# A change to a kernel

A Trainium2 kernel in Tile. Each change is traced through the code before it is run; then its result is given, and at the end why.

## The inputs

From the reference program:

~~~python
D_MODEL = 1024
BATCH = 1
SEQ = 1024
DEPTH = 1
CTX_LEN = 256
GRID_W = 64
EPS = 1e-6
N_MOD = 9
D_FF = 2816
DN_HEADS = 4
DN_DK = 128
DN_DV = 128
DN_WIDTH = DN_HEADS * DN_DV
DN_CONV = 5
DN_CHUNK = 64
AT_HEADS = 4
AT_KV_HEADS = 2
AT_GROUP = AT_HEADS // AT_KV_HEADS
AT_HD = 128
AT_WIDTH = AT_HEADS * AT_HD
ATT_SCALE = AT_HD ** -0.5
Q_BLOCK = 128
ROPE_AXIS_DIM = AT_HD // 2
ROPE_THETA = 10000.0
D_MIX = DN_WIDTH + AT_WIDTH
LEN_DN_QKV = 3 * DN_WIDTH
LEN_DN_Z = DN_WIDTH
LEN_DN_B = 2 * DN_HEADS
LEN_DN_A = 2 * DN_HEADS
LEN_AT_Q = AT_WIDTH
LEN_AT_K = AT_KV_HEADS * AT_HD
LEN_AT_V = AT_KV_HEADS * AT_HD
OFF_DN_QKV = 0
OFF_DN_Z = OFF_DN_QKV + LEN_DN_QKV
OFF_DN_B = OFF_DN_Z + LEN_DN_Z
OFF_DN_A = OFF_DN_B + LEN_DN_B
OFF_AT_Q = OFF_DN_A + LEN_DN_A
OFF_AT_K = OFF_AT_Q + LEN_AT_Q
OFF_AT_V = OFF_AT_K + LEN_AT_K
P_IN = OFF_AT_V + LEN_AT_V
kernel_name = "hybrid_deltanet_gqa_macaron_prefix_block"
_drawn_inputs = setup_inputs
def setup_inputs(seed: int = 0) -> dict:
    key = jax.random.key(seed)
    ks = jax.random.split(key, 24)
    f32 = jnp.float32
    def nrm(k, shape, scale):
        return jax.random.normal(k, shape, f32) * scale
    def gain(k, shape):
        return 1.0 + 0.02 * jax.random.normal(k, shape, f32)
    dt = jnp.exp(jax.random.uniform(ks[14], (DEPTH, 2, DN_HEADS), f32, np.log(1e-3), np.log(1e-1)))
    return {
        "x": nrm(ks[0], (BATCH, SEQ, D_MODEL), 1.0),
        "c": nrm(ks[1], (BATCH, D_MODEL), 1.0),
        "ctx": nrm(ks[2], (BATCH, CTX_LEN, D_MODEL), 1.0),
        "c_ctx": nrm(ks[3], (D_MODEL,), 1.0),
        "w_mod": nrm(ks[4], (DEPTH, D_MODEL, N_MOD * D_MODEL), D_MODEL ** -0.5),
        "b_mod": nrm(ks[5], (DEPTH, N_MOD * D_MODEL), 0.01),
        "g_ffn1": gain(ks[6], (DEPTH, D_MODEL)),
        "ffn1_w1": nrm(ks[7], (DEPTH, D_MODEL, D_FF), D_MODEL ** -0.5),
        "ffn1_w3": nrm(ks[8], (DEPTH, D_MODEL, D_FF), D_MODEL ** -0.5),
        "ffn1_w2": nrm(ks[9], (DEPTH, D_FF, D_MODEL), D_FF ** -0.5),
        "g_mix": gain(ks[10], (DEPTH, D_MODEL)),
        "w_in": nrm(ks[11], (DEPTH, D_MODEL, P_IN), D_MODEL ** -0.5),
        "dn_conv": nrm(ks[12], (DEPTH, DN_CONV, LEN_DN_QKV), DN_CONV ** -0.5),
        "dn_a_log": jnp.log(jax.random.uniform(ks[13], (DEPTH, 2, DN_HEADS), f32, 1.0, 16.0)),
        "dn_dt_bias": dt + jnp.log(-jnp.expm1(-dt)),
        "dn_norm": gain(ks[15], (DEPTH, DN_DV)),
        "q_norm": gain(ks[16], (DEPTH, AT_HD)),
        "k_norm": gain(ks[17], (DEPTH, AT_HD)),
        "w_out": nrm(ks[18], (DEPTH, D_MIX, D_MODEL), D_MIX ** -0.5),
        "g_ffn2": gain(ks[19], (DEPTH, D_MODEL)),
        "ffn2_w1": nrm(ks[20], (DEPTH, D_MODEL, D_FF), D_MODEL ** -0.5),
        "ffn2_w3": nrm(ks[21], (DEPTH, D_MODEL, D_FF), D_MODEL ** -0.5),
        "ffn2_w2": nrm(ks[22], (DEPTH, D_FF, D_MODEL), D_FF ** -0.5),
        "g_final": gain(ks[23], (D_MODEL,)),
    }
def setup_inputs(seed=0):
    import zlib
    import numpy as np
    out = dict(_drawn_inputs(seed))
    spreads = {}
    factors = {'ctx': 3.027,
     'b_mod': 4.144,
     'g_ffn1': 6.461,
     'g_mix': 6.722,
     'dn_norm': 8.0,
     'q_norm': 8.0,
     'k_norm': 8.0,
     'g_ffn2': 7.595,
     'g_final': 2.878}
    for name, (base, spread) in spreads.items():
        noise = np.random.default_rng([zlib.crc32(name.encode()), seed]).standard_normal(out[name].shape)
        drawn = base * np.exp(spread * noise) if base else spread * noise
        out[name] = __import__('jax').numpy.asarray(drawn.astype(out[name].dtype))
    for name, factor in factors.items():
        out[name] = (out[name] * factor).astype(out[name].dtype)
    return out
~~~

## The kernel

This version passes the check below. Parts that the changes do not touch are left out, as marked.

~~~python
import math
from contextlib import ExitStack
import numpy as np
import concourse.bass as bass
import concourse.tile as tile
from concourse import mybir
from concourse._compat import with_exitstack
F32 = mybir.dt.float32
F32R = mybir.dt.float32r
I32 = mybir.dt.int32
AF = mybir.ActivationFunctionType
ALU = mybir.AluOpType
AX = mybir.AxisListType
PSUM = bass.MemoryType.PSUM
DRAM = bass.MemoryType.DRAM
P = 128
D = 1024
KT = 8
T = 1024
# ... lines 20 to 25 left out
def block_kernel(ctx: ExitStack, tc: tile.TileContext, A):
    nc = tc.nc
    def open_pool(name, bufs=1, side=None, space=None):
        kw = {"reuse_waits": "tile"}
        if side:
            kw["side"] = side
        if space is not None:
            kw["space"] = space
        es = ExitStack()
        pool = es.enter_context(tc.tile_pool(name=name, bufs=bufs, **kw))
        return pool, es
    def act(out, in_, func, **kw):
        return nc.scalar.activation(out, in_, func, **kw)
    def tt(out, a, b, op, eng=None):
        return (eng or nc.vector).tensor_tensor(out=out, in0=a, in1=b, op=op)
    def stt(out, a, s, b, op0, op1):
        return nc.vector.scalar_tensor_tensor(out=out, in0=a, scalar=s, in1=b, op0=op0, op1=op1)
    def mm(out, l, r, start=True, stop=True):
        nc.tensor.matmul(out, l, r, start=start, stop=stop)
    def mm_split(out, terms):
        n = 3 * len(terms)
        i = 0
        for wh, wl, xh, xl in terms:
            for l, r in ((wh, xh), (wl, xh), (wh, xl)):
                mm(out, l, r, start=i == 0, stop=i == n - 1)
                i += 1
    const, _ = open_pool("const")
    ctx.push(_)
    dr, es_dr = open_pool("dr", space=DRAM)
    ctx.push(es_dr)
    x_in, x_sp, x_sp2 = (dr.tile([P, KT, T], F32, name=nm) for nm in ("x_in", "x_sp", "x_sp2"))
# ... lines 57 to 63 stand in the diff
    xx_d = [dr.tile([64 * n, 1024], F32, name=f"xx_d{i}") for i, n in enumerate((4, 4, 2))]
    z_d = [dr.tile([P, 512], F32, name=f"z_d{c}") for c in range(8)]
    aq_d = [dr.tile([P, 512], F32, name=f"aq_d{c}") for c in range(8)]
    ak_d = dr.tile([10, P, 256], F32, name="ak_d")
    av_d = dr.tile([10, P, 256], F32, name="av_d")
    pool_h, es_h = open_pool("h")
    pool_hb, es_hb = open_pool("hb")
    wp, es_w = open_pool("w")
    pad, _ = open_pool("pad", side="right")
    ctx.push(_)
    pad.tile([P, 56], F32, name="pad")
    hcp, es_hc = open_pool("hc", side="right")
    pool_x, es_x = open_pool("xl", side="right")
    pool_xc, es_xc = open_pool("xc", side="right")
    sp, es_s = open_pool("scr", side="right")
    gpl, es_gl = open_pool("gl", side="right")
    w2p, es_w2p = open_pool("w2p", side="right")
    ps, es_ps = open_pool("ps", space=PSUM)
    def pst(tag, name=None):
        return ps.tile([P, 512], F32, tag=tag, name=name or f"ps{tag}", bufs={"A": 3, "Y": 4, "D": 1}[tag])
    def scr(name="s"):
        return sp.tile([P, 512], F32, tag="s", name=name, bufs=4)
    wbufs = {"raw": 2, "hi": 4, "lo": 4}
    ident = const.tile([P, P], F32, name="ident")
    nc.scalar.dma_start(ident, A["masks"][0])
    xl = pool_x.tile([P, KT, T], F32, name="xl")
    xc = pool_xc.tile([P, KT, TC], F32, name="xc")
    ones = const.tile([P, P], F32, name="ones")
    nc.vector.memset(ones, 1.0)
    eps_c = const.tile([P, 1], F32, name="eps_c")
    nc.vector.memset(eps_c, EPS)
    def turn_in(xt, dst, t):
        for hf in range(2):
# ... lines 97 to 101 left out
            if hf == 0:
                act(o, i, AF.Copy)
# ... lines 104 to 108 left out
    cxt = [wp.tile([P, 1024], F32, tag="raw", name="xt", bufs=2) for _ in range(2)]
# ... lines 110 to 165 left out
    def mod_vec(q, bs):
        acc = {b: wp.tile([P, 512], F32, tag="macc", name="macc", bufs=2) for b in bs}
        for k in range(KT):
            wr = yield
            for b in bs:
# ... lines 171 to 173 left out
                else:
                    stt(acc[b], wr, c_, acc[b], ALU.mult, ALU.add)
        yield
# ... lines 177 to 183 left out
    def mod_run(qs, ahead=2, home=lambda: const.tile([P, 512], F32, tag="wm", name="wv", bufs=3)):
# ... lines 185 to 194 left out
        yield
        for i, (q, bs, k) in enumerate(todo_):
            if k == 0:
                if i:
                    next(gen, 0)
                gen = mod_vec(q, bs)
                next(gen)
            gen.send(got[i])
            fetch()
            yield
        next(gen, 0)
        yield
    def mod(b, j):
        return mods[:, b, j * 8 : j * 8 + 8]
    def gain_of(name, b, j, g):
        t = const.tile([P, 8], F32, name=name)
        stt(t, mod(b, j), 1.0, col1(g), ALU.add, ALU.mult)
# ... lines 212 to 216 left out
    def split_w(raw, spare=False, pool=None):
        pool = pool or wp
        hi = pool.tile(list(raw.shape), F32R, tag="hi", name="whi", bufs=wbufs["hi"] if pool is wp else 2)
        lo = pool.tile(list(raw.shape), F32R, tag="lo", name="wlo", bufs=wbufs["lo"] if pool is wp else 2)
        act(hi, raw, AF.Copy)
        tt(lo, raw, hi.bitcast(F32), ALU.subtract, nc.gpsimd if spare else None)
        return hi, lo
    def raw_cols(w, c0):
        raw = wp.tile([P, 2, 4, 256], F32, tag="raw", name="wr", bufs=wbufs["raw"])
        for hf in range(2):
            nc.sync.dma_start(raw[:, hf], w[hf * 512 : hf * 512 + 512, c0 : c0 + 256].rearrange("(k p) n -> p k n", p=P))
        return raw
    def split_cols(raw, spare=False):
        out = [split_w(raw[:, hf], spare) for hf in range(2)]
# ... lines 231 to 233 left out
    def raw_rows(w, r0, tag="raw"):
        raw = wp.tile([P, 2, 1024], F32, tag=tag, name="wr", bufs=2)
        for f in range(2):
            nc.sync.dma_start(raw[:, f], w[r0 + f * P : r0 + f * P + P, :])
        return raw
    def split_rows(raw, pool=None):
        return [split_w(raw[:, f], False, pool) for f in range(2)]
# ... lines 241 to 243 left out
    def adv(gen, n):
        for _ in range(n):
            next(gen, 0)
    def run(gen):
        for _ in gen:
            pass
    def split_copy(hi_, lo_, src, eng=None):
        act(hi_, src, AF.Copy)
        tt(lo_, src, hi_.bitcast(F32), ALU.subtract, eng)
    class Pair:
        def __init__(self, lay, kq, loads, order=ORD):
            self.lay, self.kq, self.loads, self.order = lay, kq, loads, order
        def load(self):
            self.raw = []
            for ld in self.loads:
                raw = self.lay.raw([P, 2, self.kq, 256])
                for j in range(2):
                    nc.sync.dma_start(raw[:, j], ld(j))
                self.raw.append(raw)
        def sums(self):
            q = lambda u, j, o: self.raw[u][:, j, :, o * P : o * P + P]
# ... lines 265 to 281 left out
    class Early(Pair):
        def load(self):
            raw = self.lay.raw([P, 2, 2, 4, P])
            for u, ld in enumerate(self.loads):
                for j in range(2):
                    nc.sync.dma_start(raw[:, u, j], ld(j)[:, :, 0:P])
            self.src = [{1: raw[:, u, 0], 2: raw[:, u, 1]} for u in range(2)]
        def sums(self):
            pass
    class HalfStep:
        def __init__(self, nm, w1, w3, w2, ahead, lay, spill):
# ... lines 293 to 301 left out
            self.gd = {(c, r): dr.tile([P, 512], F32, name=f"gd{nm}{c}_{r}") for c in range(NF2) for r in (ORD if c < NF2 - 1 else (1, 2, 3, 4))}
            self.p1d = {(c, u): dr.tile([P, 512], F32, name=f"p1d{nm}{c}_{u}") for c in ahead for u in range(2)}
# ... lines 304 to 306 left out
        def weight_stream(self, pairs):
# ... lines 308 to 311 left out
            yield
            for i, pr in enumerate(pairs):
                pr.sums()
                pr.w = {}
                for r in pr.order:
# ... lines 317 to 320 left out
                    elif n <= i + 1 < len(pairs) and r == (2 if i < n else 4):
                        pairs[i + 1].load()
                    yield
        def products(self, pr, ops, post, then=lambda u, r: None):
            banks = [{}, {}]
            for r in pr.order:
                next(self.stream, 0)
                hi, lo = pr.w[r]
                key = {1: "X", 6: "X", 5: "X", 3: "X", 7: "V", 4: "V", 2: "Y"}[r]
                for u in range(2):
                    new = key not in banks[u]
                    if new:
                        banks[u][key] = pst("w")
                    i = 0
                    for k in range(pr.kq):
                        xh, xlo = op_slices(ops[r], k)
                        for l, r_ in ((hi, xh), (lo, xh), (hi, xlo)):
                            nc.tensor.matmul(banks[u][key], l[:, u, k, :], r_, start=new and i == 0, stop=i == 3 * pr.kq - 1, skip_group_check=True)
# ... lines 339 to 347 left out
        def squares(self, d, t0, n):
# ... lines 349 to 357 left out
            act(xd, xd, AF.Copy, scale=self.a[:, d : d + 1])
        def normed(self, t0, n, fine=False):
# ... lines 360 to 362 left out
            act(rb, pn, AF.Ln, scale=1.0 / D, bias=eps_c)
            act(rb, rb, AF.Exp, scale=-0.5)
            yield
# ... lines 366 to 373 left out
            def shifted(r, k, src, c):
                h_, l_ = part(r, k)
                act(h_, src, AF.Identity, bias=c)
                stt(l_, src, c, h_.bitcast(F32), ALU.add, ALU.subtract)
            pool = None if fine else nc.gpsimd
            if t0 == 0:
                for o, r in ((0, 1), (4, 2)):
                    for k in range(4):
                        tt(y(o + k, 0), y(o + k, 0), rb, ALU.mult, pool if o else None)
                        shifted(r, k, y(o + k, 0), col(o + k))
                        yield
                return
            for k in range(4):
# ... lines 387 to 389 left out
                stt(t3, y(4 + k, 512), self.sdif[:, k : k + 1], y(k, 512), ALU.add, ALU.subtract)
                plain(7, k, t3)
                yield
            for k in range(4):
                tt(y(k, 512), y(k, 512), y(k, 0), ALU.subtract, pool)
                stt(y(k, 0), y(4 + k, 512), col(4 + k), y(k, 512), ALU.add, ALU.subtract)
                plain(6, k, y(k, 0))
                if fine:
                    yield
            yield
            for k in range(4):
                plain(5, k, y(k, 512))
            yield
            for k in range(4):
                stt(y(4 + k, 0), y(4 + k, 0), col(4 + k), y(k, 0), ALU.add, ALU.subtract)
                plain(4, k, y(4 + k, 0))
                if fine:
                    yield
            yield
            for k in range(4):
                shifted(3, k, y(4 + k, 512), col(4 + k))
        def early_post(self, c):
            keep = self.lay.keep()
            def post(u, r, b):
                k_ = keep[u]
                if r == 1:
                    act(k_, b["X"], AF.Copy)
# ... lines 417 to 432 left out
        def up_post(self, c):
# ... lines 434 to 446 left out
            def post(u, r, b):
                kp = keep[u]
                if r in (1, 7, 6):
                    kp[r] = self.lay.tmp(f"k{r}")
                    src = b["V" if r == 7 else "X"]
                    if late:
                        tt(kp[r], src, kp[1], ALU.add)
                    else:
                        act(kp[r], src, AF.Copy)
# ... lines 456 to 459 left out
                else:
                    cc_ = kp[other]
                    tt(cc_, b[src], cc_, ALU.add)
                if u == 0:
                    s_ = cc_ if other else self.lay.tmp("s12")
                    act(s_, cc_, AF.Silu)
                    kp[q] = s_
# ... lines 467 to 488 left out
        def run_up(self, hook=lambda: None):
            def then(c, u, r):
# ... lines 491 to 493 left out
                if c == NF2 - 2 and u and r in (7, 5, 3):
                    self.cur.update(next(self.gens[0]))
                if c == NF2 - 1 and u:
                    self.cur.update(next(self.gens[0]))
# ... lines 498 to 500 left out
        def chunk_ops(self, c0, n):
            new = {}
# ... lines 503 to 512 left out
            yield new
            for j, (r, i) in enumerate(parts):
                if i == 0:
                    new[r] = self.lay.op(r)
                split_copy(*(new[r][:, o + i * 512 : o + i * 512 + 512] for o in (0, 2048)), st.pop(j))
                fetch(j + m)
                if i + 1 == n:
                    yield new
# ... lines 521 to 526 left out
        def add(self, d, t0, n, p):
            xd = self.xsel(d, t0, n)
            stt(xd, p, self.gate[:, d : d + 1], xd, ALU.mult, ALU.add)
# ... lines 530 to 533 left out
        def run_down(self, hook=lambda: None):
            where = {1: ("X", 0, 0), 2: ("Y", 0, 0), 7: ("V", 1, 512), 6: ("X", 1, 0), 5: ("X", 1, 512), 4: ("V", 1, 0), 3: ("X", 0, 512)}
            for ci, (c0, n) in enumerate(self.CH):
                nxt = self.gens[ci + 1] if ci + 1 < len(self.CH) else None
                new = {}
                for half, pr in enumerate(self.downs[ci]):
# ... lines 540 to 542 left out
                    def then(u, r):
# ... lines 544 to 546 left out
                        if not nxt and not half and r == 1:
                            self.last_fetch()
                        if half and nxt:
                            new.update(next(nxt))
                        else:
                            self.x_back(1)
                    if half and nxt:
                        next(nxt)
                    self.products(pr, self.cur, post, then)
                self.cur = new
        def last_pair(self, ring, raw):
            for r, (f, t0) in {1: (0, 0), 2: (1, 512), 3: (1, 0), 4: (0, 512)}.items():
                split_copy(ring[:, 2 * f, t0 : t0 + 512], ring[:, 2 * f + 1, t0 : t0 + 512], self.last[r])
            W2 = split_rows(raw)
# ... lines 561 to 576 left out
    BA = [(0, 512), (512, 512), (T, TC)]
    BX = [(T, TC), (0, 512), (512, 512)]
    class Acts:
# ... lines 580 to 583 left out
        def joint(cls):
            c = hcp.tile([P, 2, KT, TC], F32R, tag="hc", name="hc")
            self = cls(*([pl.tile([P, 4, T], F32R, tag=t + x_, name=t + x_) for t in ("hh", "hl")] for pl, x_ in ((pool_h, "a"), (pool_hb, "b"))))
            self.c = c
            return self
        def __call__(self, k, t0, n):
            if t0 >= T:
                return self.c[:, 0, k, t0 - T : t0 - T + n], self.c[:, 1, k, t0 - T : t0 - T + n]
            h_, l_ = self.t[k // 4]
            return h_[:, k % 4, t0 : t0 + n], l_[:, k % 4, t0 : t0 + n]
    def norm(get, n, rb, acc, scr, hs, ab, eng=None):
        act(acc, get(0), AF.Square)
        for k in range(1, KT):
            sq = scr()[:, :n]
            yield
            act(sq, get(k), AF.Square)
            tt(acc, acc, sq, ALU.add, eng)
        yield
        pn = pst("D")[:, :n]
        mm(pn, ones, acc)
        act(rb, pn, AF.Ln, scale=1.0 / D, bias=eps_c)
        act(rb, rb, AF.Exp, scale=-0.5)
        yield
        a, s = ab()
        for k in range(KT):
            hn = scr()[:, :n]
            hk, lk = hs(k)
            if k in (2, 5):
                tt(hn, get(k), rb, ALU.mult)
                act(hn, hn, AF.Identity, scale=a[:, k : k + 1], bias=s[:, k : k + 1])
                act(hk, hn, AF.Copy)
                tt(lk, hn, hk.bitcast(F32), ALU.subtract, nc.gpsimd)
            else:
                stt(hn, get(k), a[:, k : k + 1], rb, ALU.mult, ALU.mult)
                act(hk, hn, AF.Identity, bias=s[:, k : k + 1])
                stt(lk, hn, s[:, k : k + 1], hk.bitcast(F32), ALU.add, ALU.subtract)
            yield
# ... lines 621 to 634 left out
    def v_out(c, pa, th=None):
        th = th or rp.tile([P, 256], F32, tag="zt", name="tv", bufs=3)
        act(th, pa, AF.Copy)
# ... lines 638 to 643 left out
    for q in range(4):
        mod_chunks((q, 4 + q), modst, other_rows if q == 0 else lambda: None)
        sl = slice(2 * q, 2 * q + 2)
        for b in (1, 0):
            stt(a1[b][:, sl], mod(b, 1)[:, sl], 1.0, col1("g_ffn1")[:, sl], ALU.add, ALU.mult)
# ... lines 649 to 670 left out
    lay1 = Layout(raw=raw_of("raw"), ext=lambda kq: ext1()[:, : kq * P].rearrange("p (k n) -> p k n", k=kq), op=op_home, tmp=tmp,
# ... lines 672 to 687 left out
    def more(gen, n):
        return [lambda: next(gen, 0)] * n
# ... lines 690 to 712 left out
    def ctx_down(g, W2, g_, hook):
        if not Yc:
            Yc.extend(pst("Y") for _ in range(4))
# ... lines 716 to 728 left out
    for g in range(NF2):
# ... lines 730 to 742 left out
        else:
            raw2 = raw_rows(f2, g * 256)
            next(hs1.stream)
# ... lines 746 to 759 left out
    next(hs1.stream)
    next(hs1.stream)
    run(mc)
# ... lines 763 to 765 left out
    next(hs1.stream)
    def ctx_end():
        for d in range(KT):
            stt(xc[:, d, :], Yc[d // 2][:, d % 2 * TC : d % 2 * TC + TC], hg1c[:, d : d + 1], xc[:, d, :], ALU.mult, ALU.add)
# ... lines 770 to 775 left out
        yield
# ... lines 777 to 779 left out
        act(rb, pn, AF.Ln, scale=1.0 / D, bias=eps_c)
        act(rb, rb, AF.Exp, scale=-0.5)
# ... lines 782 to 784 left out
    next(ce)
# ... lines 786 to 792 left out
    def while_early(u, r):
        turns[0] += 1
        t_ = turns[0]
        if t_ == 3:
            run(ce)
            for es in (es_w2p, es_gl, es_s, es_xc):
                es.close()
            xos.extend(open_pool("xo"))
# ... lines 801 to 803 left out
    run(rest[512])
# ... lines 805 to 808 left out
    def while_up():
        hooks[0] += 1
        if hooks[0] % 2:
            next(ml, 0)
# ... lines 813 to 815 left out
    run(ml)
    a2c, a2l = gain_of("a2c", 1, 4, "g_mix"), gain_of("a2l", 0, 4, "g_mix")
    w_in = A["w_in"][0]
    g_ring = xos[0].tile([P, 4, T], F32R, tag="xo5", name="g_ring")
    raw2, vraw = raw_rows(f2, (NF2 - 1) * 256), raw_cols(w_in, 2832)
    down = hs1.last_pair(g_ring, raw2)
    xs, ys = (xos[0].tile([P, 8, 512], F32, tag=t, name="sc" + t) for t in ("xo4", "xo3"))
# ... lines 823 to 826 left out
    sc2 = ring([xs[:, i] for i in range(4, 8)] + [ys[:, i] for i in range(2)])
    tok_t = ring([ys[:, 4 + i // 2, i % 2 * 256 : i % 2 * 256 + 256] for i in range(4)])
    W_v = split_cols(vraw)
    n2 = {t0: norm(lambda k, t0=t0: hs1.xsel(k, t0, 512), 512, ys[:, 6 + t0 // 512], ys[:, 2 + t0 // 512], sc2, lambda k, t0=t0: hsel(k, t0, 512),
                   lambda: (a2l, mod(0, 3)), nc.gpsimd) for t0 in (0, 512)}
    for t0 in (0, 512):
        for d in range(KT):
            down(d, t0, 512)
            nc.sync.dma_start(x_sp[:, d, t0 : t0 + 512], hs1.xsel(d, t0, 512))
            next(n2[t0])
            if t0:
                adv(n2[0], (0, 0, 0, 1, 2, 2, 2, 2)[d])
                act(xn[:, d, :], xn[:, d, :], AF.Identity, scale=a2c[:, d : d + 1], bias=mod(1, 3)[:, d : d + 1])
                split_copy(*hsel(d, T, TC), xn[:, d, :], nc.gpsimd)
# ... lines 841 to 844 left out
    run(n2[512])
# ... lines 846 to 858 left out
    def rsq(out, v, t=None):
        yi = out
        t = t if t is not None else const.tile(list(v.shape), F32, tag="rsq_t", name="rsq_t", bufs=2)
        nc.vector.tensor_single_scalar(out=yi.bitcast(I32), in_=v.bitcast(I32), scalar=1, op=ALU.arith_shift_right)
        nc.vector.tensor_scalar(out=yi.bitcast(I32), in0=yi.bitcast(I32), scalar1=-1, scalar2=0x5F3759DF, op0=ALU.mult, op1=ALU.add)
        for _ in range(3):
            stt(t, yi, -0.5, yi, ALU.mult, ALU.mult)
            tt(t, t, v, ALU.mult)
            stt(yi, t, 1.5, yi, ALU.add, ALU.mult)
# ... lines 868 to 873 left out
    class Rope:
# ... lines 875 to 877 left out
        def __call__(self, c, pa):
            b = self.batch[c]
            n = 2 * len(b)
            if c == b[0]:
                self.p = rp.tile([P, 8, P], F32, tag="xr", name="xr", bufs=2)
                self.ss = const.tile([P, 8], F32, tag="ssc", name="ssc", bufs=2)
            i = 2 * b.index(c)
            act(self.p[:, i : i + 2, :], pa.rearrange("p (h e) -> p h e", h=2), AF.Copy)
            junk = rp.tile([P, P], F32, tag="t2", name="sq", bufs=2)
            for h in range(2):
                act(junk, self.p[:, i + h, :], AF.Square, accum_out=self.ss[:, i + h : i + h + 1])
            if c == b[-1]:
                self.turn(b, n)
        def turn(self, b, n):
            rs = const.tile([P, 8], F32, tag="rsc", name="rsc", bufs=2)
            ss = self.ss[:, 0:n]
            nc.vector.tensor_scalar(out=ss, in0=ss, scalar1=1.0 / P, scalar2=EPS, op0=ALU.mult, op1=ALU.add)
            rsq(rs[:, 0:n], ss)
            for i, c in enumerate(b):
                xn = self.p[:, 2 * i : 2 * i + 2, :]
                for h in range(2):
                    stt(xn[:, h, :], xn[:, h, :], rs[:, 2 * i + h : 2 * i + h + 1], self.gain, ALU.mult, ALU.mult)
# ... lines 900 to 916 left out
    LW, CW = T + 4, TC + 4
    ml = mod_run([(q, (0,)) for q in range(10, 18)], 2, lambda: m1.tile([P, 512], F32, tag="wv", name="wv", bufs=3))
    def conv_head(kind, h, W, f):
# ... lines 920 to 922 left out
        ac = m1.tile([P, T + TC], F32, tag="ac", name="ac", bufs=2)
        segs = [(0, 0, T), (LW, T, TC)] if ctx_too else [(0, 0, T)]
# ... lines 925 to 927 left out
        for t0, n in BX if ctx_too else BL:
            pa = pst("A")
            mm_split(pa[:, :n], [(*W(k, f * P, f * P + P), *hsel(k, t0, n)) for k in range(KT)])
            po = 2 + t0 if t0 < T else LW + 2 + t0 - T
            act(pp[:, po : po + n], pa[:, :n], AF.Copy)
        for po, t0, n in segs:
            for tap in range(5):
                wcol = cols2[:, tap * 12 + ci : tap * 12 + ci + 1]
                src = pp[:, po + tap : po + tap + n]
                if tap == 0:
                    act(ac[:, t0 : t0 + n], src, AF.Copy, scale=wcol)
                else:
                    stt(ac[:, t0 : t0 + n], src, wcol, ac[:, t0 : t0 + n], ALU.mult, ALU.add)
# ... lines 941 to 946 left out
        yield
        nch = 10 if ctx_too else 8
        if kind != "v":
            pn = pst("Y")[:, 0:nch]
            for c in range(nch):
                o = c * P if c < 8 else LW + c * P - T
                mm(pn[:, c : c + 1], pp[:, o : o + P], ones[:, 0:1])
            if kind == "k":
                act(ssk[:, :, h], pn, AF.Copy)
            else:
                nc.vector.tensor_scalar(out=epsq[:, :, h], in0=pn, scalar1=P * EPS, scalar2=P * EPS * EPS, op0=ALU.mult, op1=ALU.add)
        if kind != "q":
            for c0, n in ((0, 4), (4, 4), (8, 2)):
# ... lines 960 to 964 left out
                act(tk, pt.rearrange("p (c e) -> p c e", c=4)[:, :n, :], AF.Copy)
                nc.sync.dma_start((kt_d if kind == "k" else vt_d)[c0 : c0 + n, :, h * P : (h + 1) * P].rearrange("c p e -> p c e"), tk)
    late = []
    def pump():
        for gen in list(late):
            if next(gen, "end") == "end":
# ... lines 971 to 974 left out
    def conv_heads(kind, c0, pr):
        W = []
        def head(f):
# ... lines 978 to 980 left out
            next(gen, 0)
# ... lines 982 to 997 left out
    for hf in range(2):
        raw = bp.tile([P, 4, 272], F32, name=f"bar{hf}")
        nc.sync.dma_start(raw, w_in[hf * 512 : hf * 512 + 512, 2048:2320].rearrange("(k p) n -> p k n", p=P))
        bh, bl = bp.tile([P, 4, 272], F32R, name=f"bah{hf}"), bp.tile([P, 4, 272], F32R, name=f"bal{hf}")
        act(bh, raw, AF.Copy)
        tt(bl, raw, bh.bitcast(F32), ALU.subtract)
# ... lines 1004 to 1022 left out
    act(e1, e1, AF.Exp, scale=-1.0)
# ... lines 1024 to 1031 left out
    act(e1, e1, AF.Exp, scale=-1.0)
    act(e1, e1, AF.Ln, bias=1.0)
    stt(g, g, 0.0, e1, ALU.max, ALU.add)
    act(alog, alog, AF.Exp)
    stt(g, g, -1.0, alog.unsqueeze(1).to_broadcast([P, NC, 8]), ALU.mult, ALU.mult)
# ... lines 1037 to 1042 left out
    for d in range(2):
# ... lines 1044 to 1046 left out
        for dst, m in ((egc, M["le"] if d == 0 else M["ge"]), (egt, M["gt"] if d == 0 else M["lt"]), (egl, ones)):
            pc = pst("D")
            mm(pc[:, 0:40], m, gs)
            act(dst[:, :, d * 4 : d * 4 + 4], pc[:, 0:40].rearrange("p (c h) -> p c h", h=4), AF.Exp)
# ... lines 1051 to 1053 left out
    rsq(rk, ssk, rt)
# ... lines 1055 to 1068 left out
    def stage1(pi, ci):
# ... lines 1070 to 1073 left out
        for d, (lhs, m) in enumerate((("le", "gt"), ("ge", "lt"))):
            gm = s1t("gm", bufs=2)
            for h in range(4):
                act(gm[:, h, :], M[m], AF.Copy, scale=g[:, c, d * 4 + h : d * 4 + h + 1])
# ... lines 1078 to 1083 left out
        act(E.rearrange("p h e -> p (h e)"), pD, AF.Exp)
# ... lines 1085 to 1090 left out
        yield
        for X_, dst in ((N, nt_d[pi // 2][:, (pi % 2 * 2 + ci) * 512 : (pi % 2 * 2 + ci) * 512 + 512]),) + (((E, et_d[c]),) if c < 8 else ()):
# ... lines 1093 to 1096 left out
            act(NT, pN, AF.Copy)
# ... lines 1098 to 1103 left out
    def invert():
# ... lines 1105 to 1113 left out
        yield
        for k in range(31):
# ... lines 1116 to 1119 left out
            yield
        for m in range(3):
            n = 64 * len(BATCH[m])
            act(L[0:n, m], X[0:n, m].rearrange("p r q -> p q r"), AF.Copy)
# ... lines 1124 to 1128 left out
    for pr in range(2):
        heads.extend(conv_heads("v", 1024, pr))
    before = None
    heads.pop(0)()
    for c in range(10):
        part = stage1(c // 2, c % 2)
        next(part)
        leave()
        rope_k(c, tok_mm(hsel, W, c, 256)[:, 0:256])
        if before:
            run(before)
        before = part
# ... lines 1141 to 1143 left out
    run(before)
    run(ml)
# ... lines 1146 to 1148 left out
    next(inv)
# ... lines 1150 to 1174 left out
    def slot(i, dt=F32R):
        return slot_pool[i].tile([P, 4, T], dt, tag=f"slot{i}", name=f"slot{i}")
    KIND = ("Zf", "Zb", "P0", "Q0", "P1", "Q1", "N32", "N64")
    both = {}
    def clear(j, eng):
        sl = slot(j, F32)
# ... lines 1181 to 1183 left out
    def ep_tiles():
        return [ep.tile([P, T + TC], F32R, tag=t, name=t, bufs=1) for t in ("kh", "kl")]
    def k_head(kv, stage, groups, new_ps, dst):
        kh, kl = dst
        for c0, n in groups:
            kr = stage(n)
            nc.scalar.dma_start(kr.rearrange("p (c e) -> p c e", e=P), ak_d[c0 : c0 + n, :, kv * P : (kv + 1) * P].rearrange("c p e -> p c e"))
# ... lines 1191 to 1194 left out
            act(kh[:, sl], pt[:, : n * P], AF.Copy)
            tt(kl[:, sl], pt[:, : n * P], kh[:, sl].bitcast(F32), ALU.subtract)
        return kh, kl
    def q_load(kv, t):
        ld = ep.tile([P, 2, P], F32, tag="ldq", name="ldq", bufs=3)
        nc.scalar.dma_start(ld.rearrange("p h e -> p (h e)"), aq_d[t][:, kv * 256 : kv * 256 + 256])
# ... lines 1201 to 1212 left out
    run(inv)
# ... lines 1214 to 1216 left out
    slots, es_slots = open_pool("slots", side="right")
# ... lines 1218 to 1230 left out
    ep, es_ep = open_pool("ep", side="right")
# ... lines 1232 to 1236 left out
            k0 = k_head(0, lambda n: ep.tile([P, 2, P], F32, tag="ldq", name="kr", bufs=3).rearrange("p c e -> p (c e)"), [(c, 2) for c in range(0, 10, 2)], lambda: pst("Y"), ep_tiles())
# ... lines 1238 to 1254 left out
    def load4(src, tag, bufs=2):
# ... lines 1256 to 1258 left out
    o_acc = dp.tile([P, 8, 4, P], F32, name="o_acc")
# ... lines 1260 to 1265 left out
    held = {}
    do, at = [], []
    def stage2(pi, ci):
# ... lines 1269 to 1272 left out
        act(Y, mm4(st["N32"], st["P0"]), AF.Copy)
        yield
# ... lines 1275 to 1277 left out
        act(st["P1"][b2, :, b3], pW[b2, :, b3], AF.Copy)
        pWT = mm4(Y, st["Q0"])
        nc.vector.tensor_copy(st["Q1"][b1, :, b0], pWT[b1, :, b0])
        act(st["Q1"][b2, :, b3], pWT[b2, :, b3], AF.Copy)
        for n, r_, q_, e in (("Zf", b0, b1, 0), ("Zf", b2, b3, 1), ("Zb", b1, b0, 0), ("Zb", b3, b2, 1)):
            if e:
                act(st[n][r_, :, q_], pWT[r_, :, q_], AF.Copy)
            else:
                nc.vector.tensor_copy(st[n][r_, :, q_], pWT[r_, :, q_])
        yield
        Y2 = dt_("Y", 2)
        act(Y2, mm4(st["N64"], st["P1"]), AF.Copy)
        yield
# ... lines 1291 to 1293 left out
        act(st["Zb"][l, :, u], pW2[l, :, u], AF.Copy)
        kT = load4(kT_d[c], "kT", 4)
        qT = aT = None
        at = {}
        if c < 8:
# ... lines 1299 to 1301 left out
            for d in range(2):
                at[d] = dt_("aT", 4)
                tt(at[d], ET, bc(M["le"] if d == 0 else M["ge"]), ALU.mult, nc.gpsimd)
        for d in range(2):
            if d in early[c]:
                held[c, d] = (kT, qT, at.get(d), st["Zf" if d == 0 else "Zb"])
            else:
                nc.sync.dma_start(za_d[c][0], st["Zf" if d == 0 else "Zb"].rearrange("p h e -> p (h e)"))
                nc.sync.dma_start(za_d[c][1], at[d].rearrange("p h e -> p (h e)"))
# ... lines 1311 to 1316 left out
    def unit(c, d):
# ... lines 1318 to 1323 left out
        if s is not None:
            pX = mm4(kT, s)
            for h in range(4):
                stt(vt[:, h, :], pX[:, h, :], nbe[:, c, d * 4 + h : d * 4 + h + 1], vt[:, h, :], ALU.mult, ALU.add)
        yield
        Vn = dt_("Vn", 3)
        act(Vn, mm4(Z, vt), AF.Copy)
        yield
        if c != (7 if d == 0 else 0):
            s2 = dt_(f"S{d}", 2)
            if s is not None:
                tt(s2, s, colb(egl, c, d), ALU.mult, nc.gpsimd)
            pS = mm4(kt, Vn)
            if s is None:
                act(s2, pS, AF.Copy)
            else:
                tt(s2, s2, pS, ALU.add)
            S[d] = s2
        yield
        if lat:
            pQS = mm4(qT, s)
            oc = o_acc[:, c, :, :]
            if c in o_seen:
                for h in range(4):
                    stt(oc[:, h, :], pQS[:, h, :], egc[:, c, d * 4 + h : d * 4 + h + 1], oc[:, h, :], ALU.mult, ALU.add)
            else:
                tt(oc, pQS, colb(egc, c, d), ALU.mult)
            tt(oc, oc, mm4(aT, Vn), ALU.add)
            if c in o_seen:
                both_seen.append(c)
            o_seen.add(c)
    def gated(cs_):
        n = 4 * len(cs_)
        ss = const.tile([P, 8], F32, tag="ssc", name="ssc", bufs=2)[:, 0:n]
        rs = const.tile([P, 8], F32, tag="rsc", name="rsc", bufs=2)[:, 0:n]
        ys, zs = [], []
        for i, c in enumerate(cs_):
            zs.append(load4(z_d[c], "ET", 2))
            ys.append(dt_("Y", 2))
            oc = o_acc[:, c, :, :]
            for h in range(4):
                act(ys[i][:, h, :], oc[:, h, :], AF.Square, accum_out=ss[:, 4 * i + h : 4 * i + h + 1])
# ... lines 1366 to 1376 stand in the diff
            if not do:
                do.extend((slot(0), slot(1)))
            split_copy(*(o_[:, :, c * P : (c + 1) * P] for o_ in do), py)
    def tps():
        return pd.tile([P, 512], F32, tag="t", name="pt", bufs=2)
    def new_e(n):
        return ap_.tile([P, n], F32, tag=f"e{n}", name=f"e{n}", bufs=8 if n == 512 else 4)
    def kv_head(kv, which="kv", k_=None):
        groups = ((0, 4), (4, 4), (8, 2)) if kv == 0 else ((0, 4), (4, 2), (6, 4))
        if kv:
            fl = [o_[:, 0:2, :].rearrange("p a b -> p (a b)") for o_ in at]
            if "k" in which:
                k_ = k_head(kv, lambda n: new_e(n * P), groups, tps, [f_[:, 0 : T + TC] for f_ in fl])
                if "v" not in which:
                    return k_
            tails = ep_tiles()
            v_ = [[f_[:, T + TC + c * P : T + TC + c * P + P] for c in range(6)] + [t_[:, c * P : (c + 1) * P] for c in range(4)] for f_, t_ in zip(fl, tails)]
            wide = lambda i, c0, n: fl[i][:, T + TC + c0 * P : T + TC + (c0 + n) * P] if c0 < 6 else tails[i][:, (c0 - 6) * P : (c0 - 6 + n) * P]
        else:
            k_ = k0
            ts_ = [ap_.tile([P, T + TC], F32R, tag=t, name=t, bufs=1) for t in ("vh", "vl")]
            v_ = [[t_[:, c * P : (c + 1) * P] for c in range(10)] for t_ in ts_]
            wide = lambda i, c0, n: ts_[i][:, c0 * P : (c0 + n) * P]
        for c0, n in groups:
            vr = new_e(n * P)
            nc.scalar.dma_start(vr.rearrange("p (c e) -> p c e", e=P), av_d[c0 : c0 + n, :, kv * P : (kv + 1) * P].rearrange("c p e -> p c e"))
            split_copy(wide(0, c0, n), wide(1, c0, n), vr, nc.gpsimd)
        return *k_, *v_
    def q_prep(kv, t):
        qh = ap_.tile([P, 2, P], F32R, tag="qh", name="qh", bufs=2)
        ql = ap_.tile([P, 2, P], F32R, tag="ql", name="ql", bufs=2)
        ld = q_load(kv, t)
        pt = tps()
        for j in range(2):
            nc.tensor.transpose(pt[:, j * P : (j + 1) * P], ld[:, j, :], ident)
        split_copy(qh, ql, pt[:, 0:256].rearrange("p (h e) -> p h e", h=2))
        return qh, ql
    def scores_into(kvt, q, es):
        kh, kl, vh, vl = kvt
        qh, ql = q
        nm = const.tile([P, 2, 8], F32, tag="nm", name="nm", bufs=3)
        dn = const.tile([P, 2, 4], F32, tag="dn", name="dn", bufs=3)
        for j in range(2):
            e = []
            for i, (k0, n) in enumerate(BA):
                pS = pd.tile([P, 512], F32, tag="s", name="pS", bufs=2)
                mm(pS[:, :n], qh[:, j, :], kh[:, k0 : k0 + n], start=True, stop=False)
                mm(pS[:, :n], qh[:, j, :], kl[:, k0 : k0 + n], start=False, stop=False)
                mm(pS[:, :n], ql[:, j, :], kh[:, k0 : k0 + n], start=False, stop=True)
                nc.vector.tensor_reduce(out=nm[:, j, i : i + 1], in_=pS[:, :n], axis=AX.X, op=ALU.max, negate=True)
                e.append(new_e(n))
                act(e[i], pS[:, :n], AF.Exp, bias=nm[:, j, i : i + 1], accum_out=dn[:, j, i : i + 1])
                yield
            es.append(e)
        nc.vector.tensor_reduce(out=nm[:, :, 3:4], in_=nm[:, :, 0:3], axis=AX.X, op=ALU.min)
        for j in range(2):
            act(nm[:, j, 4:7], nm[:, j, 0:3], AF.Exp, scale=-1.0, bias=nm[:, j, 3:4])
        tt(dn[:, :, 0:3], dn[:, :, 0:3], nm[:, :, 4:7], ALU.mult)
        nc.vector.reduce_sum(out=dn[:, :, 3:4], in_=dn[:, :, 0:3], axis=AX.X)
        nc.vector.reciprocal(dn[:, :, 3:4], dn[:, :, 3:4])
        tt(nm[:, :, 4:7], nm[:, :, 4:7], dn[:, :, 3:4].to_broadcast([P, 2, 3]), ALU.mult)
        for j, e in enumerate(es):
            act(e[0], e[0], AF.Copy, scale=nm[:, j, 4:5])
            nc.vector.tensor_scalar_mul(e[1], e[1], nm[:, j, 5:6])
            nc.gpsimd.tensor_scalar_mul(e[2], e[2], nm[:, j, 6:7])
    def values(kv, t, kvt, es):
        kh, kl, vh, vl = kvt
        po = pd.tile([P, 256], F32, tag="o", name="po", bufs=1)
        parts = {}
        def turn(kp):
            pt = tps()
            for i in range(2):
                for j in range(2):
                    k_ = kp * 2 + i
                    nc.tensor.transpose(pt[:, (i * 2 + j) * P : (i * 2 + j + 1) * P], es[j][k_ // 4][:, k_ % 4 * P : (k_ % 4 + 1) * P], ident)
            eh = ap_.tile([P, 512], F32R, tag="eh", name="eh", bufs=2)
            el = ap_.tile([P, 512], F32R, tag="el", name="el", bufs=2)
            split_copy(eh, el, pt)
            parts[kp] = eh, el
        turn(0)
        yield
        for kp in range(5):
            if kp < 4:
                turn(kp + 1)
            eh, el = parts[kp]
            for i in range(2):
# ... lines 1463 to 1477 stand in the diff
            live = [g_ for g_ in live if next(g_, "end") != "end"]
    def chain():
        todo_ = [((8, 0), (9, 1)), ((9, 0), (8, 1))] + [((i, 0), (7 - i, 1)) for i in range(8)]
        rows_of(todo_[0])
        rounds(stage2(0, 0), stage2(0, 1))
        yield
        for i, us in enumerate(todo_):
            if i + 1 < len(todo_):
                rows_of(todo_[i + 1])
            nxt = [stage2(1, i)] if i < 2 else [stage2(i, 0), stage2(i, 1)] if i < 5 else []
            rounds(*(unit(*u) for u in us), *nxt)
            if 1 <= i < 4:
                stage2_load(i + 1)
            if both_seen:
                gated(both_seen)
# ... lines 1493 to 1518 stand in the diff
        if s_ == "x":
            es_d.close()
            wp, es_w = open_pool("w2", side="right")
            pool_x, es_x = open_pool("xl2", side="right")
        elif s_ == "c":
            next(steps[s_], 0)
        else:
            next(steps[s_], 0)
    xl = pool_x.tile([P, KT, T], F32, name="xl2")
    nc.sync.dma_start(xl, x_sp)
    gate2 = mod(0, 5)
    a3, hg3, s3 = gain_of("a3", 0, 7, "g_ffn2"), half_gate("hg3", 0, 8), mod(0, 6)
    tt(sdif, s3[:, 4:8], s3[:, 0:4], ALU.subtract)
    def project(half, src, new_ps, after, blocks=BL):
        W = []
        for pr in range(4):
            raw = wp.tile([P, 4, 256], F32, tag="wraw", name="wr", bufs=2)
            nc.sync.dma_start(raw, A["w_out"][0][half * P : half * P + 512, pr * 256 : (pr + 1) * 256].rearrange("(k p) n -> p k n", p=P))
            W.append(split_w(raw))
        for t0, n in blocks:
            for d in range(KT):
                wh, wl = W[d // 2]
                f = d % 2
                py = new_ps()[:, :n]
                mm_split(py, [(wh[:, k, f * P : f * P + P], wl[:, k, f * P : f * P + P],
                               src[0][:, k, t0 : t0 + n], src[1][:, k, t0 : t0 + n]) for k in range(4)])
                xd = xl[:, d, t0 : t0 + n]
                stt(xd, py, gate2[:, d : d + 1], xd, ALU.mult, ALU.add)
                after(d, t0, n)
# ... lines 1548 to 1554 stand in the diff
    xo, es_xo = open_pool("xo")
    ps, es_ps = open_pool("ps2", space=PSUM)
    def pst(tag, name=None):
        tag = {"D": "A"}.get(tag, tag)
        return ps.tile([P, 512], F32, tag=tag, name=name or f"ps{tag}", bufs={"w": 6, "A": 2}[tag])
    hold = [ep.tile([P, T + TC], F32, tag=t, name="nk", bufs=1) for t in ("kh", "kl")]
    def cst(name):
        return const.tile([P, 512], F32, tag="wm", name=name, bufs=3)
    def op_tile(r):
        at_ = {1: 0, 2: 1, 4: 2, 3: 3}.get(r)
        if at_ is not None:
            return slot(at_).rearrange("p a b -> p (a b)")
        return xo.tile([P, 4096], F32R, tag=f"xo{r}", name=f"xo{r}")
    stage = []
    staged = [0]
    def staging():
        if not stage:
            two = [ep.tile([P, T + TC], F32, tag=t, name="gs", bufs=1) for t in ("kh", "kl")]
            stage.extend(t[:, o : o + 512] for t in two for o in (0, 512))
        staged[0] += 1
        i = staged[0] % 7
        return stage[i] if i < 4 else cst("gst")
    f1, f3, f2 = A["ffn2_w1"][0], A["ffn2_w3"][0], A["ffn2_w2"][0]
    lay2 = Layout(raw=raw_of("wraw"), ext=lambda kq: wp.tile([P, kq, P], F32, tag="ext", name="ext", bufs=4), op=op_tile, tmp=tmp,
                  keep=lambda: [hold[1][:, 0:512], hold[1][:, 512:1024]], staging=staging, stages=7, sq=cst, first=2, spill_here=True)
    hs2 = HalfStep("b", f1, f3, f2, (10, 9, 8, 7, 6), lay2, x_sp2)
    hs2.xl, hs2.a, hs2.s, hs2.sdif, hs2.gate = xl, a3, s3, sdif, hg3
    hs2.nacc = {0: hold[0][:, 0:512], 512: hold[0][:, 512:768], 768: hold[0][:, 768:1024]}
    hs2.nrb = {0: hold[1][:, 0:512], 512: hold[1][:, 1024:1280], 768: hold[0][:, 1024:1280]}
    NB = [(0, 512), (512, 256), (768, 256)]
    rest = {t0: hs2.normed(t0, n) for t0, n in NB}
    def after_w(d, t0, n):
# ... lines 1587 to 1589 left out
        if t0 == 768:
            if d == 0:
                run(rest[0])
            if d == 5:
                next(rest[512])
            if d in (0, 1, 3, 5):
                next(hs2.stream)
    project(4, at, lambda: pst("w"), after_w, blocks=NB)
# ... lines 1598 to 1600 left out
    def while_first(u, r):
        turn[0] += 1
        for t0 in left.get(turn[0], ()):
            next(rest[t0], 0)
# ... lines 1605 to 1610 left out
    down = hs2.last_pair(slot(1), raw_rows(f2, (NF2 - 1) * 256, "wraw"))
    fin = slot(0, F32)
    xsel = hs2.xsel
    def final(t0, n):
        tn = n // P
        acc = ep.tile([P, 512], F32, tag=("kh", "kl")[t0 // 256 % 2], name="facc", bufs=1)
        for k in range(KT):
# ... lines 1618 to 1622 left out
            act(xk, xk, AF.Copy, scale=col1("g_final")[:, k : k + 1])
            yield
# ... lines 1625 to 1627 left out
        ss = const.tile([P, 4], F32, tag="fss", name="fss", bufs=2)[:, :tn]
        rs = const.tile([P, 4], F32, tag="frs", name="frs", bufs=2)[:, :tn]
        act(ss, pn[:, :tn], AF.Sqrt, scale=1.0 / D, bias=eps_c)
        nc.vector.reciprocal(rs, ss)
        for i in range(tn):
            t = t0 // P + i
            ot = fin[:, t % 4, :]
            for hf in range(2):
# ... lines 1636 to 1639 left out
                if hf:
                    nc.vector.tensor_scalar_mul(o, pt, rs[:, i : i + 1])
                else:
                    act(o, pt, AF.Copy, scale=rs[:, i : i + 1])
            nc.sync.dma_start(A["out"][0][t * P : (t + 1) * P, :], ot)
    last = None
    for t0, n in [(0, 512), (512, 256), (768, 256)]:
# ... lines 1647 to 1650 left out
        run(fg)
# ... lines 1652 to 1658 left out
def tables():
# ... lines 1660 to 1664 left out
    t = np.arange(T)
# ... lines 1666 to 1669 left out
    ss = np.stack([-si, si], axis=-1).reshape(T, P)
    rope = np.stack([cc.reshape(8, P, P), ss.reshape(8, P, P)], axis=1)
# ... lines 1672 to 1675 left out
def kernel(**inputs):
# ... lines 1677 to 1685 left out
    aps["out"] = nc.dram_tensor("out_0", (1, T, D), F32, kind="ExternalOutput").ap()
# ... lines 1687 to 1690 left out
~~~

## The check

Each version is built for the chip and then run in the instruction-level simulator with its race detector on. The run must end, and the outputs must be finite and agree with the reference within bounds. A version can fail by a data race, a semaphore race, a deadlock, NaN or inf, wrong values, a read of memory that it has not written, or a refusal by the build. The simulator fills memory that was never written with NaN and refuses most reads of bytes that still belong to an earlier tile. Tile gives a tile its slot at its first write; tiles of one tag take their slots in the order in which the code first writes them, while other ready work may be reordered; a deadlock over slots is found when the kernel is built. The race detector takes semaphore waits and drains, with what follows from them, as order. Queue order serves between TensorE's matmuls and transposes, except in the row-tile case below; on another engine it does not order a compute instruction's write after an earlier compute instruction's read, whatever the distance. It also counts as data races, when nothing orders them, two engines on one PSUM bank and 32-partition quadrant, reads included; two matmuls from different row tiles of one tiling mode into one bank and quadrant; and two Pool instructions in which different Q7 cores both read or both write the same 16 partitions, the cores being counted from each operand's start partition. A wait on an engine's compute instruction covers its earlier compute instructions. Most reads of SBUF or PSUM bytes last written under another tensor's name are refused, padding included.

## Change 1, to the kernel above

~~~diff
--- before.py
+++ after.py
@@ -57,7 +57,7 @@
     xn_d = dr.tile([P, KT, TC], F32, name="xn_d")
     kT_d, qT_d, kt_d, vt_d = (dr.tile([10, P, 512], F32, name=nm) for nm in ("kT_d", "qT_d", "kt_d", "vt_d"))
     nt_d = [dr.tile([P, 1024 * n // 2], F32, name=f"nt_d{i}") for i, n in enumerate((4, 4, 2))]
-    at_d = [dr.tile([P, T], F32, name=f"at_d{k}") for k in range(2)]
+    at_d = dr.tile([P, 2, T], F32, name="at_d")
     et_d = [dr.tile([P, 512], F32, name=f"et_d{c}") for c in range(8)]
     za_d = [[dr.tile([P, 512], F32, name=f"za_d{c}_{i}") for i in range(2)] for c in range(8)]
     nb_d = [dr.tile([32 * n, 1024], F32, name=f"nb_d{i}") for i, n in enumerate((4, 4, 2))]
@@ -1366,11 +1366,13 @@
             s4 = ss[:, 4 * i : 4 * i + 4]
             stt(s4, s4, 1.0 / P, epsq[:, c, :], ALU.mult, ALU.add)
             tt(zs[i], zs[i], bc(gdn), ALU.mult, nc.gpsimd)
-        rsq(rs, ss)
+            tt(zs[i], zs[i], oc, ALU.mult, nc.gpsimd)
+        act(rs, ss, AF.Ln)
+        act(rs, rs, AF.Exp, scale=-0.5)
         for i, c in enumerate(cs_):
-            y, oc = ys[i], o_acc[:, c, :, :]
+            y = ys[i]
             for h in range(4):
-                stt(y[:, h, :], oc[:, h, :], rs[:, 4 * i + h : 4 * i + h + 1], zs[i][:, h, :], ALU.mult, ALU.mult)
+                act(y[:, h, :], zs[i][:, h, :], AF.Copy, scale=rs[:, 4 * i + h : 4 * i + h + 1])
             py = dps()
             for h in range(4):
                 nc.tensor.transpose(py[:, h, :], y[:, h, :], ident)
@@ -1463,15 +1465,15 @@
                 k_ = kp * 2 + i
                 for x_, (l, r_) in enumerate(((vh, eh), (vl, eh), (vh, el))):
                     mm(po, l[k_], r_[:, i * 256 : i * 256 + 256], start=k_ == 0 and x_ == 0, stop=k_ == 9 and x_ == 2)
-            yield
+            if kp < 4:
+                yield
         po = po.rearrange("p (h e) -> p h e", h=2)
         if kv == 1:
             split_copy(*(o_[:, 2:4, t * P : (t + 1) * P] for o_ in at), po)
             return
         ob = ap_.tile([P, 2, P], F32, tag="ob", name="ob", bufs=2)
         act(ob, po, AF.Copy)
-        for j in range(2):
-            nc.scalar.dma_start(at_d[2 * kv + j][:, t * P : (t + 1) * P], ob[:, j, :])
+        nc.scalar.dma_start(at_d[:, :, t * P : (t + 1) * P], ob)
     def rounds(*gens):
         live = [g_ for g_ in gens if g_ is not None]
         while live:
@@ -1493,26 +1495,34 @@
                 both_seen.clear()
             yield
     def attend():
-        pend = q = k1 = None
         kvt = kv_head(0)
+        q, k1 = q_prep(0, 0), None
+        old = new = None
         for kv in range(2):
-            q = q or q_prep(kv, 0)
             for t in range(8):
-                if (kv, t) == (0, 7):
-                    at.extend((slot(2), slot(3)))
-                    k1 = kv_head(1, "k")
                 es = []
-                rounds(scores_into(kvt, q, es), pend)
-                q = q_prep(kv, t + 1) if t < 7 else None
-                pend = values(kv, t, kvt, es)
-                if t == 7:
-                    if kv == 0:
-                        q = q_prep(1, 0)
-                    rounds(pend)
-                    pend = None
-                    if kv == 0:
-                        nxt = kv_head(1, "v", k1)
-                        kvt = nxt
+                sc = scores_into(kvt, q, es)
+                for i in range(6):
+                    next(sc)
+                    if i < 3 and old:
+                        next(old, 0)
+                    if i > 2 and new:
+                        next(new, 0)
+                    if i == 2 and (kv, t) == (0, 7):
+                        at.extend((slot(2), slot(3)))
+                        k1 = kv_head(1, "k")
+                    if i == 2 and (kv, t) == (1, 0):
+                        kvt = kv_head(1, "v", k1)
+                next(sc, 0)
+                old, new = new, values(kv, t, kvt, es)
+                if t < 7:
+                    q = q_prep(kv, t + 1)
+                elif kv == 0:
+                    q = q_prep(1, 0)
+                    kvt = *k1, None, None
+                else:
+                    run(old)
+                    run(new)
                 yield
     steps = {"c": chain(), "a": attend()}
     for s_ in "aaccacacacacacacacaccaxaaaaa":
@@ -1548,7 +1558,7 @@
     project(0, do, lambda: dps().rearrange("p h e -> p (h e)"), lambda *_: None)
     for k in range(2):
         raw = wp.tile([P, 4, 256], F32, tag="wraw", name="wr", bufs=2).rearrange("p a b -> p (a b)")
-        nc.sync.dma_start(raw, at_d[k])
+        nc.sync.dma_start(raw, at_d[:, k, :])
         split_copy(at[0][:, k, :], at[1][:, k, :], raw)
     es_pd.close()
     es_a.close()
~~~

### Trace

1. The hunks in order.
 - `at_d`: two DRAM tiles [P, T] become one [P, 2, T].
 - `gated`: `zs[i]` (tag "ET", 2 slots) also takes the product with `oc` on Pool; `rs` comes from Ln and Exp on ScalarE instead of `rsq`; `y` becomes a ScalarE Copy with a per-partition scale.
 - `values`: the last `yield` is dropped for kp = 4; the two stores of `ob` become one.
 - `attend`: `rounds` gives way to a fixed interleave with two outstanding `values` generators. Tags e512 (8), e256 (4), eh/el (2), PSUM s (2), t (2), o (1), qh/ql (2) and ep kh/kl (1) are touched.
 - The read-back becomes `at_d[:, k, :]`.

2. `at_d`. Only kv = 0 reaches `nc.scalar.dma_start(at_d[:, :, t * P : (t + 1) * P], ob)`, since kv = 1 returns first. The destination is [128, 2, 128] and so is `ob`. The old indices `2 * kv + j` were 0 and 1, so j maps to the middle dim. The reads `at_d[:, k, :]` are [128, 1024] into `raw` [128, 1024]. The eight t values cover every column for both k. The words are written under the same tile name before the read, provided v(0,7) ends before `project`; step 4 checks that. Shapes close.

3. `gated`. `oc` is assigned in the first loop before the new Pool line, so the name is right for each i. The operands `zs[i]` and `oc` are SBUF, four by 128 per partition, and start at partition 0, so each Q7 core keeps its own 16 partitions. The second Pool product reads what the first wrote; Tile tracks that dependency. `o_acc` chunk c is complete once c enters `both_seen`, and later units write other chunks.
 Value: old y = oc·rs·(z·gdn); new y = (z·gdn·oc)·rs, the same product. `ss` is mean square plus `epsq`, which is at least P·EPS² = 1.28e-10 and so positive; Ln gives about -23 at worst and Exp(11.4) is finite. The same Ln and Exp(-0.5) pair already serves `norm`. The Trainium skill's ScalarE page puts exp within some 165 ULP measured, about 2e-5 relative, which is small. A scale given as a [P,1] operand to Copy appears already in `squares`. `rs` columns 0..n-1 are written whole, and 4i+h stays below n. `ys[i]` was first written as the Square output, then overwritten after; both writes are on ScalarE, and no reader of the squares exists. No more ET or Y tiles are taken than before: at most two each for two chunks.

4. Count of calls. `values` yields after `turn(0)` and after kp = 0..3, so five yields and six calls: turn0; turn1+mm0; turn2+mm1; turn3+mm2; turn4+mm3; mm4 and output. `scores_into` yields 2×3 = 6 times, then its tail runs on the seventh `next`, which appends the second `e` and scales.
 (0,0): old = new = None; at the end new = v00. (0,1): v00 gets calls 1-3 at i = 3,4,5; then old = v00, new = v01. (0,2): v00 gets calls 4-6 at i = 0,1,2 and ends. A middle trip t: v(t-2) ends at i = 2, v(t-1) begins at i = 3. (1,7): v(1,5) ends, v(1,6) gets three calls; after the swap `run(old)` ends v(1,6), `run(new)` does all of v(1,7). v(0,7) ends at (1,1), i = 2. No generator is lost.
 The outer string has 16 letters a, and `attend` yields 16 times, the last after both runs. So everything ends before `project`.

5. Could three sets of e tiles need 12 slots in 8? Each t takes four e512 and two e256. At trip t, i = 0 takes one e512: set t-2's e[0] for both heads was last read in turn(1), at trip t-1, i = 4. Still in i = 0, turn(3) of v(t-2) is the last read of e[1]. At i = 1 sc takes another e512, then turn(4) reads e[2] (k_ = 8, 9). At i = 2 sc takes e256, whose predecessor was read in turn(4) one step earlier. At i = 3,4,5 all of set t-2 is dead. Each first write comes after the last reads that free its slot, so no cycle.

6. Staging inside the same tags. At (0,7), i = 2, `kv_head(1, "k")` takes 512, 256, 512. Live e512 then: set 6 four, set 7 head 0 two; two free for staging. Set 7's head 1 then needs two, at i = 3 and 4, while set 6 has only begun to be read. Does this stall? Under a strict rotation the next slot would be set 6's e[0], read later in the code. But Tile takes slots from a pool of freed ones, and the two staging tiles are freed by transposes already coded at i = 2. So 4 + 2 + 2 = 8 fits. e256: set 6 two, set 7 head 0 one, staging one, making 4; set 7 head 1 at i = 5 takes the freed staging slot. Exactly full, without a cycle.
 At (1,0), i = 2, V staging: v(0,6) has ended, set (0,7) holds four, set (1,0) two, staging two; e256 gives 2 + 1 + 1. V's readers are `split_copy`, coded at once. The same argument closes it.

7. K and V buffers. `kvt = *k1, None, None`: `k_head` returns a pair, so four elements unpack in `scores_into` for (1,0). V is replaced at i = 2, before `values(1, 0, kvt, es)` is made. v(0,6) and v(0,7) captured kv 0's tuple; its vh/vl live in `ap_` under their own tags and are not rewritten. `ep_tiles()` for the tails reuses kh/kl, whose last readers are the score matmuls of (0,7), i = 5, coded before. K fills `fl` columns 0..1279, V 1280..2047; outputs go to `[:, 2:4]`. No overlap; `at[:, k]` is overwritten only after the last yield.

8. Slots 2 and 3. (0,7) is the eighth a; seven c steps precede it in the string. The last `stage2` runs at chain index 4, the sixth c. So those slots have no later printed reader. The request only moves later inside the trip.

9. PSUM. `po` has one slot. v(t-1) is first written at trip t, i = 4, after v(t-2)'s output read at i = 2. The accumulation stays open across trips, but no other tile shares its bank, and `start` is set once. eh/el: after call 3 only parts[2] is live; call 4 takes the second slot. No other `values` runs between. "t" tiles are read out right after their writes; "s" is unchanged.

10. q. `q_prep(0,0)` precedes the loop; trips t < 7 prepare t+1, and (0,7) prepares (1,0). Two slots of qh/ql suffice, as scores t are all coded before the next q. nm/dn have three slots and are used inside one trip.

11. The step "x" closes `es_d` and opens pools while v(1,1) and v(1,2) are unfinished. They hold tiles in `ap_`, `pd`, the slots and `ep`, and `o_acc` belongs to `dp`, finished by the eleventh c. Where `es_d`, `es_a` and `es_pd` bind their pools is left out, but `es_a` and `es_pd` close after `project(0, ...)`.

12. Weighing. No fault was found. The riskiest new access is the e-tile first write at trip t while v(t-2) is unfinished, most of all with staging added at (0,7); turn(3) and turn(4) in i = 0 and 1, with staging tiles freed at i = 2, close it. The residual risk is a slot deadlock at that exactly full point, and a small numeric shift from Ln/Exp. The forecast is a pass.

Verdict before the run: it passes the check (chance of passing: 83 in 100).

### Result

The version passed the check.

## Why change 1 passed

A near version deadlocked:

~~~text
DeadlockException: Deadlock detected!
Tile e256_14541 (needed by I-14542, InstDMACopy from kernel.py::1190) is waiting for a slot of tag 'e256' (without tag= or offset=, a tile's tag is its name) of pool 'attn' (bufs=4); all of that tag's slots are held by e256_13993, e256_14048, e256_14336, e256_14391.
Tile ldq_15713 (needed by I-15714, InstDMACopy from kernel.py::1200) is waiting for a slot of tag 'ldq' (without tag= or offset=, a tile's tag is its name) of pool 'ep' (bufs=3); all of that tag's slots are held by ldq_14695, ldq_15008, ldq_15305.
[cut]
~~~

From that version to this one:

~~~diff
--- before.py
+++ after.py
@@ -1501,7 +1501,4 @@
         for kv in range(2):
             for t in range(8):
-                if (kv, t) == (0, 7):
-                    at.extend((slot(2), slot(3)))
-                    k1 = kv_head(1, "k")
                 es = []
                 sc = scores_into(kvt, q, es)
@@ -1512,4 +1509,9 @@
                     if i > 2 and new:
                         next(new, 0)
+                    if i == 2 and (kv, t) == (0, 7):
+                        at.extend((slot(2), slot(3)))
+                        k1 = kv_head(1, "k")
+                    if i == 2 and (kv, t) == (1, 0):
+                        kvt = kv_head(1, "v", k1)
                 next(sc, 0)
                 old, new = new, values(kv, t, kvt, es)
@@ -1518,5 +1520,5 @@
                 elif kv == 0:
                     q = q_prep(1, 0)
-                    kvt = kv_head(1, "v", k1)
+                    kvt = *k1, None, None
                 else:
                     run(old)
~~~

The tightest place is tag `e256` (4 slots) when K and V staging runs inside the new interleave. In the code `values` reads the 256-wide tiles only in `turn(4)`, its fifth call of six. `if i == 2 and (kv, t) == (0, 7):` comes after old's sixth call, so set (0,5) is dead. Live then are two tiles of (0,6), one of (0,7) and one for staging, 4 of 4; `e512` has 4 + 2 + 2 = 8 of 8. V at (1,0), `i == 2`, counts the same.

The near version called `kv_head(1, "k")` before trip (0,7)'s scores. v(0,5) had had three calls, so sets (0,5) and (0,6) held all four `e256`. The message shows four holders and a waiting DMA from `k_head`; that they are these two sets is the likely reading. The freeing `turn(4)` needs a PSUM tile of tag "t" first written after `k_head`'s own "t" tiles, and tiles of one tag are first written in code order. That closes the cycle. The near version's V call at the end of (0,7) would meet 2 + 2 + 1 = 5 tiles as well (not run alone). The deciding rule comes from the code's slot counts and the stated order of first writes within a tag.

On a chip. No chip run of this version is shown, and a pass in the simulator leaves that open.

The trace in hindsight. The forecast was right. Step 6 decided it, with step 5 for the ordinary trips: 8 of 8 `e512` and 4 of 4 `e256` once staging sits at `i == 2`. Recounted, its sums hold at both (0,7) and (1,0). Step 6 closed without naming the order of the "t" tiles, which is what makes an earlier placement circular. Step 8 on later readers of slots 2 and 3, and step 11 on which pools the closed stacks bind, rested partly on left-out lines. The pass settles step 12's doubts for the build and simulator: no slot deadlock at the full point, and the Ln/Exp shift stays within bounds.

To carry over. When generators are interleaved so that two tile sets stay live, count each tag's slots at every extra allocation and find the call that makes the last read of each held tile. An allocation coded ahead of that read can deadlock when the read itself must queue behind the allocation's work in another tag.
